# A change to a kernel

A Trainium2 kernel in raw Bass. Each change is traced through the code before it is run; then its result is given, and at the end why.

## The inputs

From the reference program:

~~~python
D_MODEL = 1024
BATCH = 1
SEQ = 256
DEPTH = 2
GRID_W = 64
CTX_LEN = 256
N_MIXERS = 2
EXPAND = 2
D_INNER = EXPAND * D_MODEL
HG_HEAD_DIM = 128
HG_HEADS = D_INNER // HG_HEAD_DIM
HG_CHUNK = 32
N_HG_LAYERS = (DEPTH + 1) // 2
MLA_NOPE_DIM = 128
MLA_ROPE_DIM = 64
MLA_V_DIM = 128
MLA_HEADS = D_INNER // MLA_V_DIM
MLA_Q_RANK = D_MODEL // 4
MLA_KV_RANK = D_MODEL // 8
MLA_SCALE = (MLA_NOPE_DIM + MLA_ROPE_DIM) ** -0.5
N_MLA_LAYERS = DEPTH // 2
ROPE_THETA = 10000.0
ROPE_AXIS_DIM = MLA_ROPE_DIM // 2
Q_BLOCK = 128
NORM_EPS = 1e-6
N_Q_HEADS = 8
N_KV_HEADS = 2
HEAD_DIM = 64
Q_PER_KV = N_Q_HEADS // N_KV_HEADS
ATTN_WIDTH = N_Q_HEADS * HEAD_DIM
KV_WIDTH = N_KV_HEADS * HEAD_DIM
WINDOW = 128
BLOCK = 128
ROPE_BASE = 10000.0
POOL_GROUPS = 4
POOL_GROUP_DIM = 64
POOL_WIDTH = POOL_GROUPS * POOL_GROUP_DIM
POOL_WINDOWS = (2, 4, 8, 16)
FOURIER_GROUPS = 4
FOURIER_GROUP_DIM = 64
FOURIER_WIDTH = FOURIER_GROUPS * FOURIER_GROUP_DIM
N_BRANCHES = 3
D_FF = 2816
def setup_inputs(seed=0):
    out = dict(first_inputs(seed))
    for name, value in second_inputs(seed + 1).items():
        if name != "x":
            out[name + "_2"] = value
    return out
def setup_inputs(seed=0):
    import zlib
    import numpy as np
    out = dict(_drawn_inputs(seed))
    spreads = {}
    factors = {'mla_qa_norm': 2.774,
     'ctx_2': 4.292,
     'norm_mix_2': 8.0,
     'norm_ffn_2': 8.0,
     'attn_sink_2': 8.0,
     'pool_scale_2': 8.0}
    for name, (base, spread) in spreads.items():
        noise = np.random.default_rng([zlib.crc32(name.encode()), seed]).standard_normal(out[name].shape)
        drawn = base * np.exp(spread * noise) if base else spread * noise
        out[name] = __import__('jax').numpy.asarray(drawn.astype(out[name].dtype))
    for name, factor in factors.items():
        out[name] = (out[name] * factor).astype(out[name].dtype)
    return out
~~~

## The kernel

This version passes the check below. Parts that the changes do not touch are left out, as marked.

~~~python
import concourse.bass as bass
from concourse import mybir
from contextlib import ExitStack, contextmanager
import numpy as np
D = 1024
KT = D // 128
CTX = 256
LAT = 256
T = CTX + LAT
NG = T // 128
EPS = 1e-6
HG_HEADS = 16
# ... lines 13 to 21 left out
ATT_SCALE = float(64) ** -0.5
# ... lines 23 to 31 left out
def raised(n):
    return n + 1
# ... lines 34 to 41 left out
    def link(self, ins):
        self.mark(ins)
        self.settle()
    @contextmanager
    def loop(self, first, end, per):
        base = self.n
        with self.eng.Fori(first, end) as i:
            self.n = base + (i - first) * per
            yield i
            if self.max_of(self.n) != base + (end - 1 - first) * per + per:
                raise ValueError(f"a turn links {self.max_of(self.n) - base - (end - 1 - first) * per} steps")
        self.n = base + (end - first) * per
# ... lines 54 to 94 left out
def build(nc, w, const, out):
    F32, I32 = mybir.dt.float32, mybir.dt.int32
    ALU, ACT, AX = mybir.AluOpType, mybir.ActivationFunctionType, mybir.AxisListType.X
    V, S, PE = nc.vector, nc.scalar, nc.tensor
    ctx = ExitStack()
    with ctx:
# ... lines 101 to 104 left out
        ps = ctx.enter_context(nc.psum_tensor("ps", [128, 8, 512], F32))[:, :, :]
        STAT = 7
        def view(ap, *dims, at=0):
            return bass.AP(ap.tensor, ap.offset + at, [list(ap.ap[0])] + [list(d) for d in dims])
# ... lines 109 to 111 left out
        ident = sb("ident", 128)
# ... lines 113 to 124 left out
        sink = sb("sink", 16)
        ARENA = 29100
        arena = sb("arena", ARENA)
# ... lines 128 to 135 left out
        at = Place()
        x_in = at(4 * D).rearrange("p (g d) -> p g d", g=4)
        v_in = [at(128) for _ in range(6)]
        at = Place()
# ... lines 140 to 156 left out
        at = Place()
# ... lines 158 to 167 left out
        vm = [a.rearrange("p (g c) -> p g c", g=NG) for a in (at(NG * 256), sqm[:, 0:NG * 256])]
        Pm = at(4 * T).rearrange("p (b t) -> p b t", b=4)
        PTm = at(2 * NG * LAT).rearrange("p (h g q) -> p h g q", h=2, g=NG)
        stm = at(32).rearrange("p (b n) -> p b n", b=4)
        mla_end = at.at
        at = Place()
        brT = at(8 * T).rearrange("p (k t) -> p k t", k=8)
        yT = at(8 * T).rearrange("p (k t) -> p k t", k=8)
        q_raw = yT[:, 0:4, :]
        kb = at(T)
        k_rot = at(LAT)
# ... lines 179 to 196 stand in the diff
        poolw = at(512).rearrange("p (l a t) -> p l a t", l=2, a=2)
        pooled = at(2 * T).rearrange("p (b t) -> p b t", b=2)
        gts = at(3 * T).rearrange("p (b t) -> p b t", b=3)
        brg = at(3 * T).rearrange("p (b t) -> p b t", b=3)
        ctx2_in = view(pooled, (D, 2), (1, D))
        at = Place()
# ... lines 203 to 225 left out
        mp_full, mp_act_kept, mp_dve_kept, rot_full, z_signed, z_kept = (
            sem("mp_full"), sem("mp_act_kept"), sem("mp_dve_kept"), sem("rot_full"), sem("z_signed"), sem("z_kept"))
        s_full, s_max, s_exp, p_ready, pt_full, pt_kept, pv_full, pv_kept = (
            sem("s_full"), sem("s_max"), sem("s_exp"), sem("p_ready"), sem("pt_full"), sem("pt_kept"), sem("pv_full"),
            sem("pv_kept"))
        in_full, in_act_kept, in_dve_kept, qj_ready, k_turned = (
            sem("in_full"), sem("in_act_kept"), sem("in_dve_kept"), sem("qj_ready"), sem("k_turned"))
        br_full, br_act_kept, br_dve_kept = sem("br_full"), sem("br_act_kept"), sem("br_dve_kept")
# ... lines 234 to 259 left out
        def norm_scalar(act, name, src, sq, n, between=lambda: None):
# ... lines 261 to 317 left out
        def modulate_scalar(act, name, shift, halves):
            act.wait_ge(coef_ready, h_no[name] + 1)
            for k in range(8):
                act.wait_ge(normed, sq_base[name] + k + 1)
                for c in halves:
                    cols = slice(c * 256, c * 256 + 256)
                    S.activation(hT[:, k, cols], hT[:, k, cols], ACT.Identity, scale=coef[:, k, c:c + 1],
                                 bias=shift[:, k, c:c + 1]).then_inc(h_ready, 1)
# ... lines 326 to 440 left out
        def comb(buf, h, u=None):
# ... lines 442 to 507 left out
        LV = (3, 4)
        KTB = (2, 5)
        STB = (3, 4, 2)
        OB = (6, 7)
# ... lines 512 to 582 left out
        def outer_tensor(pe, name, src, n, kts, freed, freed_base, ready, done=()):
            def turn(t, reused):
                for j in range(4):
# ... lines 586 to 590 left out
                    k0 = 0 if reused or j >= len(done) else done[j]
# ... lines 592 to 599 left out
        def wait_strip(eng, name, j, t):
            s = ring.stages[name]
            eng.wait_ge(strips_used, t * s["slots"] + (s["first"] + j + 1))
# ... lines 603 to 663 left out
        def mla_pairs_tensor(pe):
# ... lines 665 to 667 left out
            def pair(p, j, t, more):
# ... lines 669 to 674 left out
                for c in C_ORDER:
                    hd, qg = divmod(c, 2)
                    PE.matmul(ps[:, c, :], qpe[hd * 64:hd * 64 + 64, qg * 128:qg * 128 + 128],
                              kpe[hd * 64:hd * 64 + 64, :], start=False, stop=True).then_inc(s_full, 1)
                if more:
                    mla_project_tensor(pe, p + 1, 1 - j, t + j)
                for n, c in enumerate(C_ORDER):
                    if n == 2 and more:
                        mla_rotate_tensor(pe, p + 1)
                    pe.wait_ge(p_ready, p * 4 + n + 1)
                    if n < 2:
                        pe.wait_ge(s_exp, p * 4 + (2, 4)[n])
                    else:
                        pe.wait_ge(pt_kept, raised(p * 4 + n - 1))
# ... lines 689 to 691 left out
                    mm.then_inc(pt_full, 1)
                if more:
                    pe.wait_ge(mp_act_kept, p * 3 + 4)
                for hd in range(2):
                    pe.wait_ge(pt_kept, raised(p * 4 + hd + 3))
                    for g in range(NG):
                        mm = PE.matmul(ps[:, 4, hd * 256:hd * 256 + 256], vm[j][:, g, hd * 128:hd * 128 + 128],
                                       PTm[:, hd, g, :], start=g == 0, stop=g == NG - 1)
                mm.then_inc(pv_full, 1)
            with pe.Fori(0, PAIRS // 2 - 1) as t:
                for j in range(2):
                    pair(t * 2 + j, j, t, True)
# ... lines 704 to 711 stand in the diff
            n, groups = T - c0, range(2 * l, NG)
            name = f"in{l}"
            ring.wait_loaded(pe, name, 0, 0)
            wj = strip(name, 0, 8)
# ... lines 716 to 718 left out
            mm.then_inc(in_full, 1)
            for g in range(NG):
# ... lines 721 to 725 left out
            for j in range(4):
# ... lines 727 to 729 left out
                for k in range(8):
                    mm = PE.matmul(ps[:, 2 + j, 0:n], wj[:, k, (j % 2) * 128:(j % 2) * 128 + 128], hT[:, k, c0:T],
                                   start=k == 0, stop=k == 7)
                if j % 2:
# ... lines 734 to 744 stand in the diff
                        mm = PE.matmul(ps[:, first_bank + n_g // 2, (n_g % 2) * 256:(n_g % 2) * 256 + 256],
# ... lines 746 to 834 stand in the diff
                        if m == 0:
                            ring.wait_loaded(pe, name, j, t)
                        if j == 0:
                            pe.wait_ge(gates_ready, raised(t * 6 + (3 * m + 24 * l)))
                        wj = strip(name, j, 8)
                        for k in range(8):
                            mm = PE.matmul(ps[:, j, 0:n], wj[:, k, m * 128:m * 128 + 128], hT[:, k, c0:T], start=k == 0, stop=k == 7)
                        if m == 0:
                            mm.then_inc(mg_full, 1)
                        else:
# ... lines 845 to 850 stand in the diff
                        for k in range(k0, k1):
                            mm = PE.matmul(ps[:, 3 + j, 0:n], wj[:, k, m * 128:m * 128 + 128], brT[:, k, c0:T],
                                           start=k == k0, stop=k == k1 - 1)
                        if j < 2 or m == 0:
                            mm.then_inc(mg_full, 1)
                strip_used(mm)
        def wait_merge(eng, l, t, m, bank):
            if m == 1 and bank in (0, 1, 2, 5):
                wait_strip(eng, f"merge{l}", min(bank, 3), t)
            else:
                eng.wait_ge(mg_full, t * 8 + (32 * l + (4 if m else 1) + bank))
        def out_tensor(pe, l):
            n, c0 = T - CTX * l, CTX * l
            pe.wait_ge(gates_ready, raised(24 * l + 24))
            for j in range(4):
                ring.wait_loaded(pe, f"out{l}", j, 0)
                wj = strip(f"out{l}", j, 8)
                for m in range(2):
                    for k in range(8):
                        if j == 0 and m == 0:
                            pe.wait_ge(y_ready, raised(8 * l + k + 1))
# ... lines 872 to 876 left out
        def up_tensor(pe, l):
            n, c0 = T - CTX * l, CTX * l
# ... lines 879 to 897 left out
        def _(pe):
# ... lines 899 to 901 left out
            for n, rows in enumerate(VROWS):
                bank, col = (6, at_) if n < 5 else (7, 0)
# ... lines 904 to 937 left out
            for idx in range(10):
                hg_core_after(pe, PAIRS - 1, idx)
                for j, k in early[4 * idx:4 * idx + 4]:
                    if k == 0:
                        ring.wait_loaded(pe, "hg_out", j, 0)
                    if j == 0 and k == 0:
                        pe.wait_ge(o_ready, raised(EARLY))
                    PE.matmul(ps[:, j, :], strip("hg_out", j, 16)[:, k, :], oz[:, k, :], start=k == 0, stop=False)
            def o_heads(k):
                if k >= EARLY:
                    pe.wait_ge(o_ready, raised(k + 1))
# ... lines 949 to 953 left out
            pe.wait_ge(pv_kept, raised(8))
            pe.wait_ge(ctx2_loaded, 16)
            for k in range(KT):
                for g in range(2):
                    mm = PE.transpose(ps[:, 4 + k // 2, (k % 2) * 256 + g * 128:(k % 2) * 256 + g * 128 + 128],
                                      ctx2_in[:, g, k * 128:k * 128 + 128], ident)
# ... lines 960 to 962 left out
            pe.wait_ge(x_copied, KT + 4)
            norm_tensor(pe, "mla_post", lambda k: ozm[:, k, :], ones, LAT)
            for l in range(2):
# ... lines 966 to 972 stand in the diff
                norm_tensor(pe, f"ffn{l}", lambda k: hT[:, k, 0:n], ones, n)
                up_tensor(pe, l)
                pe.wait_ge(conv_ready, FT * (l + 1))
                outer_tensor(pe, f"down{l}", lambda k: hid[:, k, 0:n], n, FT, x_added, XB[f"down{l}"],
                             lambda k: pe.wait_ge(hid_ready, raised(FT * l + k + 1)))
            norm_tensor(pe, "final", lambda k: hT[:, k, 0:LAT], ones, LAT)
            pe.wait_ge(h_ready, FINAL_READY)
            for k in range(KT):
                for g in range(2):
                    mm = PE.transpose(ps[:, k // 2, (k % 2) * 256 + g * 128:(k % 2) * 256 + g * 128 + 128],
                                      hT[:, k, g * 128:g * 128 + 128], ident)
                if k % 2:
                    mm.then_inc(o_turned, 1)
        def hg_project_scalar(act, i, idx):
            wait_projected(act, i, idx)
            bank = ps[:, idx % 2, :]
            m = idx % 2
            first_turn = isinstance(i, int) and i == 0
            if idx < 4:
# ... lines 992 to 996 left out
                S.activation(k_st[:, d, m * T:m * T + T], bank, ACT.Sigmoid, scale=-1.0).then_inc(act_freed, 1)
# ... lines 998 to 1034 left out
        def mla_scalar(act):
# ... lines 1036 to 1050 left out
            def pair(p, more):
                for n, c in enumerate(C_ORDER):
                    if n == 2 and more:
                        query_keep(p + 1)
                    act.wait_ge(s_max, p * 4 + n + 1)
                    S.activation(Pm[:, c, :], ps[:, c, :], ACT.Exp, scale=MLA_SCALE, bias=stm[:, c, 1:2],
                                 accum_out=stm[:, c, 2:3]).then_inc(s_exp, 1)
                if more:
                    keys_keep(p + 1)
                for n, c in enumerate(C_ORDER):
                    hd, qg = divmod(c, 2)
                    act.wait_ge(pt_full, p * 4 + n + 1)
                    S.activation(PTm[:, hd, :, qg * 128:qg * 128 + 128],
                                 ps[:, 2 + n % 2, :].rearrange("p (g q) -> p g q", g=NG), ACT.Copy).then_inc(pt_kept, 1)
# ... lines 1065 to 1071 left out
        def in_scalar(act, l):
            b = base(l)
            c0 = CTX * l
            act.wait_ge(in_full, b["full"] + 1)
            S.activation(kb, ps[:, 0, :], ACT.Copy).then_inc(in_act_kept, 1)
            for j in range(4):
                if j % 2:
                    wait_strip(act, f"in{l}", 1 + j // 2, 0)
                else:
                    act.wait_ge(in_full, b["full"] + 2 + j // 2)
# ... lines 1082 to 1127 stand in the diff
                for m in range(2):
                    act.wait_ge(mg_read, raised(t * 2 + (m + 8 * l)))
                    for j in range(3):
                        wait_merge(act, l, t, m, j)
                        S.activation(gts[:, j, 0:n], ps[:, j, 0:n], ACT.Sigmoid).then_inc(gates_ready, 1)
        def up_scalar(act, l):
            n = T - CTX * l
            def tap(k, f, part):
                return vecs[:, bass.ds(f + (CONV + (l * 3 + k) * 44 + part * FT), 1)]
            with act.Fori(0, FT // 2) as t:
                for j in range(2):
                    f = t * 2 + j
                    wait_strip(act, f"up{l}", j, t)
                    if j == 0:
                        act.wait_ge(hid_ready, raised(f + FT * l))
                    for part in range(2):
                        S.activation(acc[:, 2 * j + part, 0:n], ps[:, 2 * j + part, 0:n], ACT.Identity,
                                     scale=tap(1, f, part)).then_inc(tap_ready, 1)
                for j in range(2):
                    f = t * 2 + j
                    act.wait_ge(conv_ready, f + (FT * l + 1))
                    S.activation(sgf[:, j, 0:n], acc[:, 2 * j + 1, 0:n], ACT.Sigmoid).then_inc(sf_ready, 1)
        @block.scalar
        def _(act):
# ... lines 1152 to 1194 left out
            for l in range(2):
                n, c0 = T - CTX * l, CTX * l
# ... lines 1197 to 1225 left out
        def hg_scores_vector(dve, st, i, term):
            src = [ps[:, LV[b], :].rearrange("p (u t) -> p u t", u=4) for b in range(2)]
            dst = [A_w[:, 4 * b:4 * b + 4, :] for b in range(2)]
# ... lines 1229 to 1247 left out
        def hg_states_vector(dve, st, i):
            for s in range(3):
                dve.wait_ge(st_full, i * 3 + s + 1)
                for hd in range(2):
                    for d in range(2):
                        src = ps[:, STB[s], (hd * 2 + d) * 128:(hd * 2 + d) * 128 + 128]
                        dst = St[:, d, hd, s, :]
                        if s == 0:
                            ins = V.tensor_copy(dst, src)
                        else:
                            tot = Tw[:, d * PC + (hd * 4 + CHAIN[d][s]) * 128:][:, 0:1]
                            ins = V.scalar_tensor_tensor(dst, St[:, d, hd, s - 1, :], tot, src, ALU.mult, ALU.add)
# ... lines 1260 to 1263 left out
        def hg_gate_vector(dve, i, idx):
# ... lines 1265 to 1267 left out
            bank = ps[:, idx % 2, :]
# ... lines 1269 to 1282 left out
        def post_vector(dve, st, name, gate, gain, c0, n):
# ... lines 1284 to 1287 left out
            for k in range(8):
                dve.wait_ge(normed, sq_base[name] + k + 1)
                for s in range(n // 256):
                    c = s + c0 // 256
                    cols = slice(c0 + s * 256, c0 + s * 256 + 256)
                    ins = V.scalar_tensor_tensor(xT[:, k, cols], hT[:, k, s * 256:s * 256 + 256], coef[:, k, c:c + 1],
                                                 xT[:, k, cols], ALU.mult, ALU.add)
                ins.then_inc(x_added, 1)
        def hg_mods_vector(dve, i, s_):
            name, l, group = mod_tiles(i, s_)
            dst, bias = mod_target(name, l)
            mod_add_vector(dve, mod_number(i, s_), mod_bank(s_), dst, group, bias)
        def rope_vector(st, dst, raw, rot, cos, sin, tmp):
            V.tensor_tensor(tmp, rot, sin, ALU.mult)
            st.link(V.tensor_tensor(dst, raw, cos, ALU.mult))
            return V.tensor_tensor(dst, dst, tmp, ALU.add)
        def mla_vector(dve, st):
# ... lines 1305 to 1331 left out
            def rope_turn(p):
                dve.wait_ge(rot_full, p + 2)
                rope_vector(st, qpe, qpe, ps[:, 5, 256:512], cosm, sinm, qrot).then_inc(mp_dve_kept, 1)
            def pair(p, j, t, more):
                for n, c in enumerate(C_ORDER):
                    dve.wait_ge(s_full, p * 4 + n + 1)
                    st.link(V.reduce_max(stm[:, c, 0:1], ps[:, c, :], AX))
                    V.tensor_scalar(stm[:, c, 1:2], stm[:, c, 0:1], -MLA_SCALE, None, ALU.mult).then_inc(s_max, 1)
                if more:
                    rope_keep(p + 1)
                for n, c in enumerate(C_ORDER):
                    dve.wait_ge(s_exp, p * 4 + n + 1)
                    st.link(V.reciprocal(stm[:, c, 3:4], stm[:, c, 2:3]))
                    V.tensor_scalar(Pm[:, c, :], Pm[:, c, :], stm[:, c, 3:4], None, ALU.mult).then_inc(p_ready, 1)
# ... lines 1346 to 1348 left out
                dve.wait_ge(pv_full, p + 1)
                zs = view(ozm, (1, T), at=p * T)
                V.tensor_tensor(zs, ps[:, 4, :], zs, ALU.mult).then_inc(pv_kept, 1)
# ... lines 1352 to 1354 left out
            with st.loop(0, PAIRS // 2 - 1, 2 * 9) as t:
                for j in range(2):
                    pair(t * 2 + j, j, t, True)
            pair(PAIRS - 2, 0, PAIRS // 2 - 1, True)
            pair(PAIRS - 1, 1, PAIRS // 2 - 1, False)
        def in_vector(dve, st, l):
# ... lines 1361 to 1430 stand in the diff
                for m in range(2):
                    M = t * 2 + m
                    dve.wait_ge(y_ready, raised(M + 8 * l))
                    for j in range(3):
                        dve.wait_ge(gates_ready, raised(M * 3 + (24 * l + j + 1)))
                        wait_merge(dve, l, t, m, 3 + j)
                        ins = V.tensor_tensor(brg[:, j, 0:n], ps[:, 3 + j, 0:n], gts[:, j, 0:n], ALU.mult)
                    ins.then_inc(mg_read, 1)
                    dve.wait_ge(mg_read, raised(M + (8 * l + 1)))
                    st.link(V.tensor_tensor(brg[:, 0, 0:n], brg[:, 0, 0:n], brg[:, 1, 0:n], ALU.add))
                    V.tensor_tensor(view(yT, (1, n), at=M * T + c0), brg[:, 0, 0:n], brg[:, 2, 0:n], ALU.add).then_inc(y_ready, 1)
        def add_gated(k, bank, gate, l):
            for c in range(l, 2):
                cols = view(xT, (1, 256), at=k * T + c * 256)
                ins = V.scalar_tensor_tensor(cols, ps[:, bank, (c - l) * 256:(c - l) * 256 + 256],
                                             gate(k, c), cols, ALU.mult, ALU.add)
            ins.then_inc(x_added, 1)
# ... lines 1448 to 1456 left out
        def up_vector(dve, st, l):
            n, ns = T - CTX * l, 2 - l
            def tap(k, f, part):
                return vecs[:, bass.ds(f + (CONV + (l * 3 + k) * 44 + part * FT), 1)]
            with st.loop(0, FT // 2, 4) as t:
                for j in range(2):
                    f = t * 2 + j
                    dve.wait_ge(tap_ready, f * 2 + (2 * FT * l + 2))
                    for k, (d0, s0) in ((0, (1, 0)), (2, (0, 1))):
                        for part in range(2):
                            a = 2 * j + part
                            dst = view(acc, (256, ns), (1, 255), at=a * T + d0)
                            src = ps[:, a, 0:n].rearrange("p (s t) -> p s t", s=ns)[:, :, s0:s0 + 255]
                            ins = V.scalar_tensor_tensor(dst, src, tap(k, f, part), dst, ALU.mult, ALU.add)
# ... lines 1471 to 1485 left out
        def _(dve):
# ... lines 1487 to 1562 left out
            for l in range(2):
                n, c0 = T - CTX * l, CTX * l
# ... lines 1565 to 1598 left out
        def _(pool):
# ... lines 1600 to 1611 left out
            for l in range(2):
                for g in range(4):
                    e = g % 2 * 64
                    pool.dma_start(poolw[e:e + 64, l, g // 2, e:e + 64], w["pool_w_2"][l, g]).then_inc(tab_loaded, 16)
def tables():
# ... lines 1617 to 1637 left out
    out["rotm"] = turn(32)
    inv = (np.float32(10000.0) ** (-np.arange(16, dtype=f) / np.float32(16))).astype(f)
    ang = np.stack([row[:, None] * inv, col[:, None] * inv], axis=1)
    full = np.repeat(ang[:, :, None, :], 2, axis=2).reshape(LAT, 64)
# ... lines 1642 to 1651 stand in the diff
        for u in range(LAT):
            lo, hi = max(u - win // 2, 0), min(u - win // 2 + win, LAT)
            pm[lo:hi, g, u] = 1.0 / (hi - lo)
            pm[u, g, u] -= 1.0
    out["poolm"] = pm.reshape(2, 128, 4, LAT).transpose(1, 0, 2, 3).astype(f)
    ang = 2 * np.pi * ((np.arange(256)[:, None] * np.arange(256)[None, :]) % 256) / 256
    dt = np.concatenate([np.cos(ang), np.sin(ang)], axis=1) / 16
    out["dftm"] = dt.reshape(2, 128, 512).transpose(1, 0, 2).astype(f)
    ang = 2 * np.pi * ((np.arange(64)[:, None] * np.arange(64)[None, :]) % 64) / 64
    dc = np.zeros((128, 2, 128))
# ... lines 1662 to 1685 left out
~~~

## The check

Each version is built for the chip and then run in the instruction-level simulator with its race detector on. The run must end, and the outputs must be finite and agree with the reference within bounds. A version can fail by a data race, a semaphore race, a deadlock, NaN or inf, wrong values, a read of memory that it has not written, or a refusal by the build. The simulator fills memory that was never written with NaN and refuses most reads of bytes that still belong to an earlier tile.

## Change 1, to the kernel above

~~~diff
--- before.py
+++ after.py
@@ -179,18 +179,17 @@
         vb = at(NG * 128).rearrange("p (g c) -> p g c", g=NG)
         ub = at(NG * 256).rearrange("p (g c) -> p g c", g=NG)
         fb = at(NG * 256).rearrange("p (g c) -> p g c", g=NG)
-        qj = at(T)
-        q_rot = at(LAT)
-        sc = at(4 * T).rearrange("p (b t) -> p b t", b=4)
-        PTb = at(NG * LAT).rearrange("p (g q) -> p g q", g=NG)
-        stb = at(32).rearrange("p (b n) -> p b n", b=4)
+        sc = at(4 * T).rearrange("p (u h t) -> p u h t", u=2, h=2)
+        PTb = at(2 * T).rearrange("p (h t) -> p h t", h=2)
+        stb = at(40).rearrange("p (u n c) -> p u n c", u=2, n=5)
+        nsink = at(16)
         fcs = at(2 * T).rearrange("p (b t) -> p b t", b=2)
         b_tables = at.at
         if mla_end > b_tables:
             raise ValueError("the tables lie over the pairs")
         cosb, sinb, rotb = at(LAT), at(LAT), at(128)
         cosm, sinm, rotm = at(LAT), at(LAT), at(128)
-        amask = at(2 * T).rearrange("p (g t) -> p g t", g=2)
+        amask = at(256).rearrange("p (g t) -> p g t", g=2)
         poolm = at(2 * 4 * 256).rearrange("p (s g t) -> p s g t", s=2, g=4)
         dftm = at(2 * 512).rearrange("p (s t) -> p s t", s=2)
         dftc = at(256).rearrange("p (a t) -> p a t", a=2)
@@ -704,8 +703,38 @@
             pair(PAIRS - 2, 0, PAIRS // 2 - 1, True)
             pair(PAIRS - 1, 1, PAIRS // 2 - 1, False)
         def base(l):
-            return dict(combo=32 + 32 * l, pv=8 + 16 * l, rot=9 + 5 * l, qj=1 + 5 * l, pvk=8 + 4 * l,
+            return dict(unit=32 + 12 * l, ptf=32 + 24 * l, kt=12 * l, pv=8 + 12 * l, rot=9 + 3 * l, qj=1 + 3 * l, pvk=8 + 4 * l,
                         full=5 * l, act=5 * l, dve=3 + 5 * l, br=12 * l, brd=6 * l, bract=4 * l)
+        def att_units(l):
+            return [(j, g) for j in range(4) for g in ((0, 2, 3) if l == 0 else (2, 3))]
+        def att_banks(u):
+            return 2 + 2 * (u % 2)
+        def att_out(j):
+            return 7 if j % 2 == 0 else 0
+        def att_scores_tensor(pe, l, u):
+            b = base(l)
+            j, g = att_units(l)[u]
+            bank = att_banks(u)
+            if u >= 2:
+                pe.wait_ge(s_exp, b["unit"] + u - 1)
+            elif u == 1:
+                pe.wait_ge(qj_ready, b["qj"] + 3)
+            else:
+                pe.wait_ge(qj_ready, b["qj"] + 2)
+            head = lambda h2: slice(h2 * 64, h2 * 64 + 64)
+            if g == 0:
+                for gc in range(2):
+                    for h2 in range(2):
+                        mm = PE.matmul(ps[:, bank + h2, gc * CTX:gc * CTX + CTX], q_raw[head(h2), j, gc * 128:gc * 128 + 128],
+                                       kb[head(h2), 0:CTX], start=True, stop=True)
+            else:
+                q0 = CTX * (1 - l) + (g - 2) * 128
+                for h2 in range(2):
+                    PE.matmul(ps[:, bank + h2, :], q_raw[head(h2), j, q0:q0 + 128], kb[head(h2), :], start=True, stop=False)
+                for h2 in range(2):
+                    mm = PE.matmul(ps[:, bank + h2, (5 - g) * 128:(5 - g) * 128 + 128], ident, amask[:, g - 2, :],
+                                   start=False, stop=True)
+            mm.then_inc(s_full, 1)
         def in_tensor(pe, l):
             b = base(l)
             c0 = CTX * l
@@ -734,11 +763,19 @@
                     strip_used(mm)
                 else:
                     mm.then_inc(in_full, 1)
+            lat = slice(CTX - c0, T - c0)
             for s, first_bank in ((3, 6), (4, 0)):
                 ring.wait_loaded(pe, name, s, 0)
                 if s == 4:
-                    pe.wait_ge(in_act_kept, b["act"] + 1)
+                    pe.wait_ge(in_act_kept, b["act"] + 3)
                     pe.wait_ge(in_dve_kept, b["dve"] + 1)
+                    PE.matmul(ps[:, 2, 0:LAT], rotb, kb[:, CTX:T], start=True, stop=True).then_inc(rot_full, 1)
+                    PE.matmul(ps[:, 3, 0:LAT], rotb, q_raw[:, 0, lat], start=True, stop=True).then_inc(rot_full, 1)
+                    pe.wait_ge(in_act_kept, b["act"] + 5)
+                    for j in range(1, 4):
+                        mm = PE.matmul(ps[:, 4 + j // 3, (j - 1) % 2 * LAT:(j - 1) % 2 * LAT + LAT], rotb, q_raw[:, j, lat],
+                                       start=True, stop=True)
+                    mm.then_inc(rot_full, 1)
                 wj = strip(name, s, 8)
                 for n_g, g in enumerate(groups):
                     for k in range(8):
@@ -746,89 +783,82 @@
                                        hT[:, k, g * 128:g * 128 + 128], wj[:, k, :], start=k == 0, stop=k == 7)
                     if n_g == 1 and l == 0:
                         mm.then_inc(in_full, 1)
+                    if s == 4 and n_g == len(groups) // 2 - 1:
+                        att_scores_tensor(pe, l, 0)
+                        if l == 0:
+                            att_scores_tensor(pe, l, 1)
                 strip_used(mm)
-            pe.wait_ge(in_act_kept, b["act"] + 2)
-            PE.matmul(ps[:, 2, 0:LAT], rotb, kb[:, CTX:T], start=True, stop=True).then_inc(rot_full, 1)
-        def attend_tensor(pe, l):
+            if l == 1:
+                att_scores_tensor(pe, l, 1)
+        def attend_tensor(pe, l, between):
             b = base(l)
-            groups = range(2 * l, NG)
-            nc_, nseq = 2 * len(groups), 2 - l
-            combos = [(h2, g) for h2 in range(2) for g in groups]
-            pe.wait_ge(in_act_kept, b["act"] + 5)
+            units = att_units(l)
+            head = lambda h2: slice(h2 * 64, h2 * 64 + 64)
+            def values(u):
+                j, g = units[u]
+                pe.wait_ge(pt_kept, raised(b["unit"] + u + 1))
+                pe.wait_ge(k_turned, b["kt"] + u + 1)
+                if j >= 2:
+                    pe.wait_ge(pv_kept, raised(b["pvk"] + j - 1))
+                nk, nq, q0 = (2, 256, 0) if g == 0 else (4, 128, g * 128)
+                for kg in range(nk):
+                    for h2 in range(2):
+                        mm = PE.matmul(ps[head(h2), att_out(j), q0:q0 + nq], vb[:, kg, head(h2)], PTb[:, h2, kg * nq:kg * nq + nq],
+                                       start=kg == 0, stop=kg == nk - 1)
+                mm.then_inc(pv_full, 1)
             pe.wait_ge(in_dve_kept, b["dve"] + 5 - 2 * l)
-            pe.wait_ge(qj_ready, b["qj"] + 1)
-            with pe.Fori(0, 4) as j:
-                PE.matmul(ps[:, 0, 0:LAT], rotb, q_raw[:, j, LAT * (1 - l):LAT * (1 - l) + LAT], start=True, stop=True).then_inc(rot_full, 1)
-                pe.wait_ge(qj_ready, j + (b["qj"] + 2))
-                def scores(c):
-                    h2, g = combos[c]
-                    nk = CTX if g < 2 else T
-                    if c >= 4:
-                        pe.wait_ge(s_max, j * nc_ + (b["combo"] + c - 3))
-                    PE.matmul(ps[:, 2 + c % 4, 0:nk], qj[h2 * 64:h2 * 64 + 64, g * 128:g * 128 + 128], kb[h2 * 64:h2 * 64 + 64, 0:nk],
-                              start=True, stop=True).then_inc(s_full, 1)
-                scores(0)
-                scores(1)
-                for s in range(nc_ // 2):
-                    if 2 * s + 2 < nc_:
-                        scores(2 * s + 2)
-                        scores(2 * s + 3)
-                    for c in (2 * s, 2 * s + 1):
-                        h2, g = combos[c]
-                        kgs = 2 if g < 2 else 4
-                        pe.wait_ge(p_ready, j * nc_ + (b["combo"] + c + 1))
-                        pe.wait_ge(pt_kept, raised(j * nc_ + (b["combo"] + c - 1)))
-                        for kg in range(kgs):
-                            mm = PE.transpose(ps[:, (6, 1)[c % 2], kg * 128:kg * 128 + 128],
-                                              sc[:, c % 4, kg * 128:kg * 128 + 128], ident)
-                        mm.then_inc(pt_full, 1)
-                    if s == 0:
-                        pe.wait_ge(pv_kept, raised(j + b["pvk"]))
-                    pe.wait_ge(pt_kept, raised(j * nc_ + (b["combo"] + 2 * s + 2)))
-                    g0 = g - g % 2
-                    for kg in range(kgs):
-                        mm = PE.matmul(ps[h2 * 64:h2 * 64 + 64, 7, g0 * 128:g0 * 128 + 256], vb[:, kg, h2 * 64:h2 * 64 + 64],
-                                       PTb[:, kg, :], start=kg == 0, stop=kg == kgs - 1)
-                    mm.then_inc(pv_full, 1)
+            for u, (j, g) in enumerate(units):
+                if u + 2 < len(units):
+                    att_scores_tensor(pe, l, u + 2)
+                if u:
+                    values(u - 1)
+                pe.wait_ge(p_ready, b["unit"] + u + 1)
+                for h2 in range(2):
+                    if u:
+                        pe.wait_ge(*((pt_kept, raised(b["unit"] + u)) if h2 == 0 else (k_turned, b["kt"] + u)))
+                    for n in range(4):
+                        dst = n if g else n % 2 * 2 + n // 2
+                        mm = PE.transpose(ps[:, (6, 1)[h2], dst * 128:dst * 128 + 128], sc[:, u % 2, h2, n * 128:n * 128 + 128], ident)
+                    mm.then_inc(pt_full, 1)
+            between()
+            values(len(units) - 1)
+        def spectra_tensor(pe, l):
+            n = 0
+            for ct in range(2):
+                for s in range(l, 2):
+                    for st in range(2):
+                        mm = PE.matmul(ps[:, 2 + n, :], fb[:, 2 * s + st, ct * 128:ct * 128 + 128], dftm[:, st, :],
+                                       start=st == 0, stop=st == 1)
+                    mm.then_inc(br_full, 1)
+                    n += 1
         def branches_tensor(pe, l):
             b = base(l)
             seqs = range(l, 2)
-            pe.wait_ge(pv_kept, raised(b["pvk"] + 4))
             for gp in range(2):
                 for s in seqs:
-                    for e in range(2):
-                        for st in range(2):
-                            mm = PE.matmul(ps[e * 64:e * 64 + 64, gp, s * 256:s * 256 + 256],
+                    for st in range(2):
+                        for e in range(2):
+                            mm = PE.matmul(ps[e * 64:e * 64 + 64, (1, 6)[gp], s * 256:s * 256 + 256],
                                            ub[:, 2 * s + st, (2 * gp + e) * 64:(2 * gp + e) * 64 + 64], poolm[:, st, 2 * gp + e, :],
                                            start=st == 0, stop=st == 1)
                 mm.then_inc(br_full, 1)
-            n = 0
-            for ct in range(2):
-                for s in seqs:
-                    bank = 2 + n
-                    for st in range(2):
-                        mm = PE.matmul(ps[:, bank, :], fb[:, 2 * s + st, ct * 128:ct * 128 + 128], dftm[:, st, :],
-                                       start=st == 0, stop=st == 1)
-                    mm.then_inc(br_full, 1)
-                    n += 1
+            def second(ct):
+                for i, s in enumerate(seqs):
+                    n = ct * len(seqs) + i
+                    pe.wait_ge(br_dve_kept, b["brd"] + (n + 1 if n < 2 else n + 3))
+                    dst = ps[:, (7, 4)[ct], s * 256:s * 256 + 256]
+                    PE.matmul(dst, dftc[:, 0, :], fcs[:, n % 2, 0:256], start=True, stop=False)
+                    PE.matmul(dst, dftc[:, 1, :], fcs[:, n % 2, 256:512], start=False, stop=True).then_inc(br_full, 1)
+            second(0)
             for gp in range(2):
-                pe.wait_ge(br_dve_kept, b["brd"] + gp + 1)
-                PE.matmul(ps[:, gp, l * 256:512], poolw[:, l, gp, :], pooled[:, gp, l * 256:512], start=True, stop=True).then_inc(br_full, 1)
-            n = 0
-            for ct in range(2):
-                for s in seqs:
-                    pe.wait_ge(br_dve_kept, b["brd"] + 3 + n)
-                    PE.matmul(ps[:, 6, s * 256:s * 256 + 256] if ct == 0 else ps[:, 7, s * 256:s * 256 + 256], dftc[:, 0, :],
-                              fcs[:, n % 2, 0:256], start=True, stop=False)
-                    mm = PE.matmul(ps[:, 6, s * 256:s * 256 + 256] if ct == 0 else ps[:, 7, s * 256:s * 256 + 256], dftc[:, 1, :],
-                                   fcs[:, n % 2, 256:512], start=False, stop=True)
-                    mm.then_inc(br_full, 1)
-                    n += 1
+                pe.wait_ge(br_dve_kept, b["brd"] + 3 + gp)
+                PE.matmul(ps[:, (3, 6)[gp], l * 256:512], poolw[:, l, gp, :], pooled[:, gp, l * 256:512], start=True, stop=True).then_inc(br_full, 1)
+            second(1)
         def merge_tensor(pe, l):
             b = base(l)
             n, c0 = T - CTX * l, CTX * l
             name = f"merge{l}"
-            pe.wait_ge(br_act_kept, b["bract"] + 4)
+            pe.wait_ge(pv_kept, raised(b["pvk"] + 4))
             with pe.Fori(0, 4) as t:
                 for m in range(2):
                     for j in range(3):
@@ -845,6 +875,7 @@
                             strip_used(mm)
                     if m == 0:
                         ring.wait_loaded(pe, name, 3, t)
+                        pe.wait_ge(br_act_kept, b["bract"] + 4)
                     pe.wait_ge(mg_read, raised(t * 2 + (m + 8 * l)))
                     wj = strip(name, 3, 8)
                     for j, (k0, k1) in enumerate(((0, 4), (4, 6), (6, 8))):
@@ -966,7 +997,7 @@
                 n, c0 = T - CTX * l, CTX * l
                 norm_tensor(pe, f"mix{l}", lambda k: hT[:, k, :], ones, T)
                 in_tensor(pe, l)
-                attend_tensor(pe, l)
+                attend_tensor(pe, l, lambda: spectra_tensor(pe, l))
                 branches_tensor(pe, l)
                 merge_tensor(pe, l)
                 out_tensor(pe, l)
@@ -1082,46 +1113,42 @@
                 S.activation(q_raw[:, j, 0:T - c0], ps[:, 2 + j, 0:T - c0], ACT.Copy).then_inc(in_act_kept, 1)
         def attend_scalar(act, l):
             b = base(l)
-            groups = range(2 * l, NG)
-            nc_ = 2 * len(groups)
-            combos = [(h2, g) for h2 in range(2) for g in groups]
-            with act.Fori(0, 4) as j:
-                def exp(c):
-                    nk = CTX if combos[c][1] < 2 else T
-                    h2 = combos[c][0]
-                    act.wait_ge(s_max, j * nc_ + (b["combo"] + c + 1))
-                    S.activation(sc[:, c % 4, 0:nk], sc[:, c % 4, 0:nk], ACT.Exp, bias=stb[:, c % 4, 1:2],
-                                 accum_out=stb[:, c % 4, 2:3])
-                    S.activation(stb[:, c % 4, 3:4], sink[:, bass.ds(j + (l * 8 + h2 * 4), 1)], ACT.Exp,
-                                 bias=stb[:, c % 4, 1:2]).then_inc(s_exp, 1)
-                def keep(c):
-                    h2, g = combos[c]
-                    kgs = 2 if g < 2 else 4
-                    act.wait_ge(pt_full, j * nc_ + (b["combo"] + c + 1))
-                    if c % 2 == 0:
-                        act.wait_ge(pv_full, j * (nc_ // 2) + (b["pv"] + c // 2))
-                    S.activation(PTb[:, 0:kgs, (g % 2) * 128:(g % 2) * 128 + 128],
-                                 ps[:, (6, 1)[c % 2], 0:kgs * 128].rearrange("p (g q) -> p g q", g=kgs), ACT.Copy).then_inc(pt_kept, 1)
-                exp(0)
-                exp(1)
-                for s in range(nc_ // 2):
-                    if 2 * s + 2 < nc_:
-                        exp(2 * s + 2)
-                        exp(2 * s + 3)
-                    keep(2 * s)
-                    keep(2 * s + 1)
-                act.wait_ge(pv_full, j * (nc_ // 2) + (b["pv"] + nc_ // 2))
-                S.activation(view(brT, (1, T - CTX * l), at=j * T + CTX * l), ps[:, 7, CTX * l:T], ACT.Copy).then_inc(pv_kept, 1)
+            units = att_units(l)
+            def exps(u):
+                j, g = units[u]
+                act.wait_ge(s_max, b["unit"] + u + 1)
+                n, nk = (4, 256) if g == 0 else (2, 512)
+                for c in range(n):
+                    h2, k0 = c * nk // T, c * nk % T
+                    S.activation(sc[:, u % 2, h2, k0:k0 + nk], ps[:, att_banks(u) + h2, k0:k0 + nk], ACT.Exp, scale=ATT_SCALE,
+                                 bias=stb[:, u % 2, 1, c:c + 1], accum_out=stb[:, u % 2, 3, c:c + 1])
+                S.activation(stb[:, u % 2, 2, 0:n], stb[:, u % 2, 2, 0:n], ACT.Exp).then_inc(s_exp, 1)
+            def heads_out(j):
+                act.wait_ge(pv_full, b["pv"] + (j + 1) * (3 - l))
+                S.activation(brT[:, j, CTX * l:T], ps[:, att_out(j), CTX * l:T], ACT.Copy).then_inc(pv_kept, 1)
+            exps(0)
+            for u, (j, g) in enumerate(units):
+                if u + 1 < len(units):
+                    exps(u + 1)
+                act.wait_ge(pt_full, b["ptf"] + 2 * u + 1)
+                if u:
+                    act.wait_ge(pv_full, b["pv"] + u)
+                S.activation(PTb[:, 0, :], ps[:, 6, :], ACT.Copy).then_inc(pt_kept, 1)
+                if u and units[u - 1][0] < j:
+                    heads_out(j - 1)
+            heads_out(3)
         def branches_scalar(act, l):
             b = base(l)
             ns = 2 - l
+            def four(ct):
+                act.wait_ge(br_full, b["br"] + (3 * ns + 2 if ct == 0 else 4 * ns + 4))
+                S.activation(brT[:, 6 + ct, l * 256:T], ps[:, (7, 4)[ct], l * 256:T], ACT.Copy).then_inc(br_act_kept, 1)
+            four(0)
             for gp in range(2):
-                act.wait_ge(br_full, b["br"] + 2 + 2 * ns + gp + 1)
-                S.activation(brT[:, 4 + gp, l * 256:T], ps[:, gp, l * 256:T], ACT.Identity,
+                act.wait_ge(br_full, b["br"] + 3 * ns + 2 + gp + 1)
+                S.activation(brT[:, 4 + gp, l * 256:T], ps[:, (3, 6)[gp], l * 256:T], ACT.Identity,
                              scale=vecs[:, PSC + 2 * l + gp:PSC + 2 * l + gp + 1]).then_inc(br_act_kept, 1)
-            for ct in range(2):
-                act.wait_ge(br_full, b["br"] + 4 + 2 * ns + ns * (ct + 1))
-                S.activation(brT[:, 6 + ct, l * 256:T], ps[:, 6 + ct, l * 256:T], ACT.Copy).then_inc(br_act_kept, 1)
+            four(1)
         def merge_scalar(act, l):
             n = T - CTX * l
             with act.Fori(0, 4) as t:
@@ -1361,70 +1388,79 @@
             b = base(l)
             wait_strip(dve, f"in{l}", 0, 0)
             V.tensor_copy(vb.rearrange("p g c -> p (g c)"), ps[:, 1, :]).then_inc(in_dve_kept, 1)
-            for s, buf, bank in ((3, ub, 6), (4, fb, 0)):
-                for n in range(2 - l):
-                    if n == 0 and l == 0:
-                        dve.wait_ge(in_full, b["full"] + 1 + s)
-                    else:
-                        wait_strip(dve, f"in{l}", s, 0)
-                    g = 2 * l + 2 * n
-                    V.tensor_copy(buf[:, g:g + 2, :], ps[:, bank + n, :]).then_inc(in_dve_kept, 1)
+            def keep(s, buf, bank, n):
+                if n == 0 and l == 0:
+                    dve.wait_ge(in_full, b["full"] + 1 + s)
+                else:
+                    wait_strip(dve, f"in{l}", s, 0)
+                g = 2 * l + 2 * n
+                V.tensor_copy(buf[:, g:g + 2, :], ps[:, bank + n, :]).then_inc(in_dve_kept, 1)
+            if l == 0:
+                V.tensor_scalar(nsink, sink, -1.0, None, ALU.mult)
+            for n in range(2 - l):
+                keep(3, ub, 6, n)
             dve.wait_ge(rot_full, b["rot"] + 1)
             rope_vector(st, kb[:, CTX:T], kb[:, CTX:T], ps[:, 2, 0:LAT], cosb, sinb, k_rot).then_inc(qj_ready, 1)
+            lat = slice(CTX * (1 - l), CTX * (1 - l) + LAT)
+            dve.wait_ge(rot_full, b["rot"] + 2)
+            rope_vector(st, q_raw[:, 0, lat], q_raw[:, 0, lat], ps[:, 3, 0:LAT], cosb, sinb, fcs[:, 0, 0:LAT]).then_inc(qj_ready, 1)
+            dve.wait_ge(rot_full, b["rot"] + 3)
+            three = lambda ap: view(ap, (0, 3), (1, LAT))
+            rope_vector(st, q_raw[:, 1:4, lat], q_raw[:, 1:4, lat], view(ps[:, 4, :], (LAT, 3), (1, LAT)), three(cosb), three(sinb),
+                        view(sc, (LAT, 3), (1, LAT))).then_inc(qj_ready, 1)
+            if l == 0:
+                att_top_vector(dve, st, l, 0)
+                keep(4, fb, 0, 0)
+                att_top_vector(dve, st, l, 1)
+                keep(4, fb, 0, 1)
+            else:
+                att_top_vector(dve, st, l, 0)
+                keep(4, fb, 0, 0)
+                att_top_vector(dve, st, l, 1)
+        def att_top_vector(dve, st, l, u):
+            b = base(l)
+            j, g = att_units(l)[u]
+            nh = 2 if g == 0 else 1
+            n, nk = 2 * nh, T // nh
+            heads = lambda ap: view(ap, (4, 2), (0, nh), at=l * 8 + j)
+            part = lambda k: view(stb, (nh, 2), (1, nh), at=(u % 2) * 20 + k * 4)
+            dve.wait_ge(s_full, b["unit"] + u + 1)
+            st.link(V.reduce_max(stb[:, u % 2, 0, 0:n], view(ps[:, att_banks(u), :], (nk, n), (1, nk)), AX))
+            st.link(V.scalar_tensor_tensor(part(1), part(0), -ATT_SCALE, heads(nsink), ALU.mult, ALU.min))
+            V.tensor_tensor(part(2), part(1), heads(sink), ALU.add).then_inc(s_max, 1)
         def attend_vector(dve, st, l):
             b = base(l)
-            groups = range(2 * l, NG)
-            nc_ = 2 * len(groups)
-            combos = [(h2, g) for h2 in range(2) for g in groups]
-            lat0 = CTX * (1 - l)
-            with st.loop(0, 4, 1 + 4 * nc_) as j:
-                dve.wait_ge(rot_full, j + (b["rot"] + 2))
-                raw = view(q_raw, (1, LAT), at=j * T + lat0)
-                V.tensor_tensor(q_rot, ps[:, 0, 0:LAT], sinb, ALU.mult)
-                if l == 0:
-                    V.tensor_copy(qj[:, 0:CTX], view(q_raw, (1, CTX), at=j * T))
-                st.link(V.tensor_tensor(qj[:, CTX:T], raw, cosb, ALU.mult))
-                V.tensor_tensor(qj[:, CTX:T], qj[:, CTX:T], q_rot, ALU.add).then_inc(qj_ready, 1)
-                def top(c):
-                    h2, g = combos[c]
-                    nk = CTX if g < 2 else T
-                    x = sc[:, c % 4, 0:nk]
-                    dve.wait_ge(s_full, j * nc_ + (b["combo"] + c + 1))
-                    if c >= 4:
-                        dve.wait_ge(pt_full, j * nc_ + (b["combo"] + c - 3))
-                    if g < 2:
-                        st.link(V.tensor_scalar(x, ps[:, 2 + c % 4, 0:nk], ATT_SCALE, None, ALU.mult))
-                    else:
-                        st.link(V.scalar_tensor_tensor(x, ps[:, 2 + c % 4, 0:nk], ATT_SCALE, amask[:, g - 2, :], ALU.mult, ALU.add))
-                    st.link(V.reduce_max(stb[:, c % 4, 0:1], x, AX))
-                    V.tensor_scalar(stb[:, c % 4, 1:2], stb[:, c % 4, 0:1], sink[:, bass.ds(j + (l * 8 + h2 * 4), 1)], -1.0,
-                                    ALU.max, ALU.mult).then_inc(s_max, 1)
-                def norm(c):
-                    h2, g = combos[c]
-                    nk = CTX if g < 2 else T
-                    dve.wait_ge(s_exp, j * nc_ + (b["combo"] + c + 1))
-                    st.link(V.tensor_tensor(stb[:, c % 4, 4:5], stb[:, c % 4, 2:3], stb[:, c % 4, 3:4], ALU.add))
-                    st.link(V.reciprocal(stb[:, c % 4, 5:6], stb[:, c % 4, 4:5]))
-                    V.tensor_scalar(sc[:, c % 4, 0:nk], sc[:, c % 4, 0:nk], stb[:, c % 4, 5:6], None, ALU.mult).then_inc(p_ready, 1)
-                top(0)
-                top(1)
-                for s in range(nc_ // 2):
-                    if 2 * s + 2 < nc_:
-                        top(2 * s + 2)
-                        top(2 * s + 3)
-                    norm(2 * s)
-                    norm(2 * s + 1)
+            units = att_units(l)
+            for u, (j, g) in enumerate(units):
+                n, nk = (4, 256) if g == 0 else (2, 512)
+                dve.wait_ge(s_exp, b["unit"] + u + 1)
+                st.link(V.tensor_tensor(stb[:, u % 2, 3, 0:n], stb[:, u % 2, 3, 0:n], stb[:, u % 2, 2, 0:n], ALU.add))
+                st.link(V.reciprocal(stb[:, u % 2, 4, 0:n], stb[:, u % 2, 3, 0:n]))
+                for c in range(n):
+                    x = view(sc, (1, nk), at=(u % 2) * 2 * T + c * nk)
+                    ins = V.tensor_scalar(x, x, stb[:, u % 2, 4, c:c + 1], None, ALU.mult)
+                ins.then_inc(p_ready, 1)
+                if u + 2 < len(units):
+                    att_top_vector(dve, st, l, u + 2)
+                dve.wait_ge(pt_full, b["ptf"] + 2 * u + 2)
+                if u:
+                    dve.wait_ge(pv_full, b["pv"] + u)
+                V.tensor_copy(PTb[:, 1, :], ps[:, 1, :]).then_inc(k_turned, 1)
         def branches_vector(dve, l):
             b = base(l)
             ns = 2 - l
+            def spectra(n):
+                dve.wait_ge(br_full, b["br"] + n + 1)
+                if n >= 2:
+                    dve.wait_ge(br_full, b["br"] + 2 * ns + 2 + n - 1)
+                V.tensor_copy(fcs[:, n % 2, :], ps[:, 2 + n, :]).then_inc(br_dve_kept, 1)
+            for n in range(2):
+                spectra(n)
             for gp in range(2):
-                dve.wait_ge(br_full, b["br"] + gp + 1)
-                V.tensor_copy(pooled[:, gp, l * 256:T], ps[:, gp, l * 256:T]).then_inc(br_dve_kept, 1)
-            for n in range(2 * ns):
-                dve.wait_ge(br_full, b["br"] + 3 + n)
-                if n >= 2:
-                    dve.wait_ge(br_full, b["br"] + 4 + 2 * ns + n - 1)
-                V.tensor_copy(fcs[:, n % 2, :], ps[:, 2 + n, :]).then_inc(br_dve_kept, 1)
+                dve.wait_ge(br_full, b["br"] + 2 * ns + gp + 1)
+                V.tensor_copy(pooled[:, gp, l * 256:T], ps[:, (1, 6)[gp], l * 256:T]).then_inc(br_dve_kept, 1)
+            for n in range(2, 2 * ns):
+                spectra(n)
         def merge_vector(dve, st, l):
             n, c0 = T - CTX * l, CTX * l
             with st.loop(0, 4, 2) as t:
@@ -1642,10 +1678,10 @@
     out["cosb"] = np.tile(np.cos(full).T, (2, 1)).astype(f)
     out["sinb"] = np.tile(np.sin(full).T, (2, 1)).astype(f)
     out["rotb"] = turn(16)
-    am = np.zeros((128, 2, T), f)
+    am = np.zeros((128, 2, 128), f)
     q = np.arange(LAT).reshape(2, 128)
     for g in range(2):
-        am[:, g, CTX:] = np.where(np.abs(q[g][:, None] - np.arange(LAT)[None, :]) <= 128, 0, -1e30)
+        am[:, g] = np.where(np.abs(q[g][:, None] - q[1 - g][None, :]) <= 128, 0, -8e30)
     out["amask"] = am
     pm = np.zeros((LAT, 4, LAT), np.float64)
     for g, win in enumerate((2, 4, 8, 16)):
~~~

### Trace

1. The diff in order.
 - Layout: `qj`, `q_rot` removed; `sc` (u, h, t), `PTb` (h, t), `stb` 40 wide, new `nsink`; `amask` shrinks to 256.
 - `base`: new `unit`, `ptf`, `kt`, `pv`, `rot`, `qj`. New `att_units`, `att_banks`, `att_out`, `att_scores_tensor` (banks 2-5, `s_full`).
 - `in_tensor`: rotations into banks 2-5 and two early score units.
 - `attend_tensor`: transposes into 6 and 1, values into 7 or 0; `spectra_tensor` passed as `between`; `branches_tensor` reordered; `merge_tensor` waits moved.
 - ACT: `attend_scalar`, `branches_scalar`. DVE: `in_vector`, `att_top_vector`, `attend_vector`, `branches_vector`.
 - Tables: `amask` holds 128 columns at -8e30.

2. Space. The replaced run was 512+256+2048+1024+32 = 3872 words; it is now 2048+1024+40+16 = 3128, so `b_tables` drops by 744 to 8192+512+256+512+1024+1024+3128+1024 = 15672. Does `mla_end > b_tables` now raise? The pair layout up to `vm` is left out, so this stays undecided. `nsink` is at words 14632-14647 and is written only in layer 0; whether the feed-forward buffers reach it before layer 1 is also left out.

3. Counts. Layer 0 has 12 units, layer 1 has 8. `s_full`, `s_max`, `s_exp`, `p_ready` rise once per unit from 32 (8 pairs of 4): 32, then 44, which is `unit`. `pt_full` rises twice per unit: 32, then 56, which is `ptf`. `pt_kept` rises once per unit (ACT half only), waited through `raised`. `pv_full` 8 then 20 matches `pv`. `rot_full`: the pairs end at p=7 with 9, then three per layer. `qj_ready`: three per layer. `br_full` in layer 0: 4+2+2+2+2 = 12; `br_dve_kept` 6; `br_act_kept` 4. `k_turned` from 0 assumes no earlier increment; its other uses, if any, are left out. The printed counts agree.

4. Early rotations. `in_act_kept` act+3 means `kb`, q0 and q1 are copied, so banks 2 and 3 are free; act+5 frees 4 and 5. j=1,2,3 land at bank 4 column 0, bank 4 column 256, bank 5 column 0, and `view(ps[:, 4, :], (LAT, 3), (1, LAT))` reads exactly those. The in-place ropes start after `rot_full`, so PE has finished reading the raw values. Unit 0 waits qj+2, after DVE read banks 2 and 3; unit 1 waits qj+3, after banks 4 and 5. No cycle: DVE reaches qj+3 with only strip 3 and the rotations done. This closes.

5. Scores and mask. `(5 - g) * 128` puts g=2 at columns 384-511 and g=3 at 256-383, the opposite latent block, matching `q[1 - g]`. -8e30 times `ATT_SCALE` is -1e30. `start=False` adds where the score matmul set the bits. For g=0, blocks n=0,1,2,3 go to 0,2,1,3, so `PTb[:, h2, kg*256:]` holds both query groups of key group kg. This closes.

6. Score banks. Unit u≥2 waits `s_exp` unit+u-1, the count after `exps(u-2)`. DVE read that bank before `s_max`, on which `exps(u-2)` waited. This closes.

7. Reuse of `sc`. Slot `u % 2` is written by ACT in `exps(u)`, scaled by DVE, and read by PE transposes. What orders `exps(2)`, which writes slot 0, after the transposes of unit 0, which read slot 0?
 - PE iteration 0: `att_scores_tensor(pe, l, 2)`, wait `p_ready` 33, four transposes of `sc[:, 0, 0, ...]` giving `pt_full` 33, then four of `sc[:, 0, 1, ...]` giving 34.
 - ACT: `exps(0)`, `exps(1)`, then `act.wait_ge(pt_full, b["ptf"] + 2 * u + 1)` = 33, the copy of bank 6, then iteration 1 begins with `exps(2)`, behind `act.wait_ge(s_max, b["unit"] + u + 1)` = 35.
 ACT itself has waited only for the h2=0 half.

8. Does `s_max` 35 carry the second half? DVE iteration 0 waits `s_exp` 33, scales slot 0, raises `p_ready` to 33, then runs `att_top_vector(dve, st, l, 2)`, which raises `s_max` to 35. Only afterwards comes `dve.wait_ge(pt_full, b["ptf"] + 2 * u + 2)` = 34. The top needs `s_full` 35, raised by scores 2, which PE issues before any transpose of unit 0. So `s_max` 35 implies nothing about `pt_full` 34.

9. What does `exps(2)` write? Unit 2 is (0, 3), so n=2, nk=512: c=0 writes `sc[:, 0, 0, 0:512]` and c=1 writes `sc[:, 0, 1, 0:512]`. The c=1 write and PE's h2=1 reads of unit 0 touch the same SBUF bytes, with no wait between them. The removed code had `dve.wait_ge(pt_full, j * nc_ + (b["combo"] + c - 3))` in `top`, which passed the whole read on to `exp` through `s_max`; that wait went with the block.

10. Middle trip, `exps(6)` against unit 4, both slot 0. ACT has waited `pt_full` 32+9 = 41, the first half of unit 4, and `pv_full` 8+4, the values of unit 3. `s_max` 39 comes from the top in DVE iteration 4, again ahead of its wait for 42. PE's second half additionally waits `k_turned` 4, which can only move it later. Last trip, `exps(11)` against unit 9: ACT has waited 32+19 = 51; the second half is 52. `heads_out(2)` in ACT iteration 9 waits `pv_full` 8+9, values of unit 8, issued before the unit 9 transposes. The gap remains throughout. The Trainium skill describes the engines as running in parallel and synchronising only through semaphores, so the time taken by the bank 6 copy gives no order.

11. `PTb` and banks 6, 1. ACT overwrites half 0 after `pv_full` pv+u, DVE half 1 likewise. PE reuses bank 6 after `pt_kept`, bank 1 after `k_turned`. These close.

12. Output banks. Values for j=3 use bank 0, freed by `pv_kept` of j=1. Bank 7 for `second(0)`: `heads_out(2)` precedes the half-0 copies of units 10 and 11 on ACT, a strict FIFO by the Trainium skill's TensorE page, and `values(11)` waits the last copy's completion count. Bank 0 in merge waits `pv_kept` pvk+4.

13. Branches. Spectra use banks 2-5 after `p_ready` of the last unit. `second(1)` n=2 waits brd+5, the copy out of bank 4. Pool products in 3 and 6 wait brd+3 and brd+4. Banks 3-5 in merge wait `br_act_kept`. These close.

14. Weighing. The gap in steps 7-10 exists in both layers from unit 2 on: ACT's exponentials overwrite the h2=1 scores while PE may still be transposing them. It is a missing order on every schedule, visible in printed lines. The pair end, `nsink` across the feed-forward and earlier use of `k_turned` stay undecided and rank lower. The forecast is that the race detector stops on `sc`, between the activation of `exps(2)` and the transposes of unit 0.

Verdict before the run: it fails with a data race (chance of passing: 10 in 100).

### Result

The version failed with a data race.

~~~text
RaceCondition: Single-core race (core 0)
WRITE(arena) without proper synchronization with prior op READ(arena) which is PE instruction #3326, but this WRITE is only synchronized with PE instructions through #3323.
Prior Instruction I-3036 :  PE Matmult out=[dt.float32@ps_set+640:[[4096, 128], [1, 128]]] in=[dt.float32@ident_set:[[128, 128], [1, 128]], dt.float32@arena_set+12288:[[29100, 128], [1, 128]]] start_tensor_calc=True stop_tensor_calc=True is_transpose=True tile_size=(128, 128) tile_position=(0, 0) 
Current Instruction I-5527 : ACT Activation out=[dt.float32@arena_set+12032:[[29100, 128], [1, 512]], dt.float32@arena_set+14605:[[29100, 128], [1, 1]]] in=[dt.float32@ps_set+1536:[[4096, 128], [1, 512]], dt.float32@arena_set+14597:[[29100, 128], [1, 1]], 0.125, 0] func=ActivationFunctionType.Exp 
~~~

## Trying a fix

Steps 7 to 9 already found this fault. The write at `arena_set+12032`, reading `ps_set+1536` (bank 3), is c=1 of `exps(2)`; the PE read at `arena_set+12288` is the h2=1, n=2 transpose of unit 0. `exps` must wait for both halves of unit u-2.

~~~diff
--- before.py
+++ after.py
@@ -1118,4 +1118,6 @@
                 j, g = units[u]
                 act.wait_ge(s_max, b["unit"] + u + 1)
+                if u >= 2:
+                    act.wait_ge(pt_full, b["ptf"] + 2 * u - 2)
                 n, nk = (4, 256) if g == 0 else (2, 512)
                 for c in range(n):
~~~

`ptf + 2 * u - 2` is the count after both transpose halves of unit u-2, so slot `u % 2` is free before `exps(u)`. Those transposes need only exponentials, scalings, copies and values that ACT and DVE reach earlier, so no cycle arises, and no count changes. The race should be gone; what remains is what it hid: `nsink` kept across the feed-forward and earlier use of `k_turned`, both resting on left-out lines. A pass is more likely than not. Chance of passing: 77 in 100.

The patched version passed the check.

The run confirms that the wait closes the race; it was not run on a chip. The patch cures the fault. It gives up overlap of the writes to half 0 (c=0, and c=1 too where g=0) with the h2=1 transposes of unit u-2. Raising ACT's bank 6 wait to `2 * u + 2` would also order them. "is c=1 of `exps(2)`" holds: unit 6 against `exps(8)` has the same addresses, and the message names no unit, but PE instruction #3326, counted through the kernel, is a transpose of unit 0. "values that ACT and DVE reach earlier" is loose: the value matmuls run on PE, ahead of those transposes in its own order, so the claim of no cycle stands.

## Why change 1 failed

The next writer of a slot needs an order after its last read. In the parent, `top` waited `s_full` for scores that PE issued after the transposes of the slot's previous combo, and that protected the slot; `dve.wait_ge(pt_full, j * nc_ + (b["combo"] + c - 3))` in `top`, run only for c >= 4, repeated that order. The rule comes from the message and the Trainium skill's overview: engines run in parallel, and unsynced access to the same memory is a real hazard. A chip could therefore transpose overwritten scores; how often is not run.

The trace in hindsight. The forecast was right. Steps 7 to 9 decided it and hold. Recounted: 41 and 42 for unit 4, 51 and 52 for unit 9, `pv_full` 17 in `heads_out(2)`, and `sc` at 11520; all hold.

Step 2's doubts about `mla_end` and `nsink`, and step 3's about earlier use of `k_turned`, rested on left-out lines. The failing run got past the build, so the check on `mla_end` did not raise. The patched version leaves all three places alone and passes, which settles them for the check.

To carry over. When the reads of a slot are signalled in parts, check that the next writer of the slot is ordered after every part, by a wait for the last part's count or by any signal that itself comes only after the last part is complete. A removed wait may have been passing that order on through another engine's semaphore.
